# A change to a kernel

A Trainium2 kernel in raw Bass for eight cores. Each change is traced through the code before it is run; then its result is given, and at the end why.

## The inputs

From the reference program:

~~~python
D_MODEL = 1024
BATCH = 8
SEQ = 4096
DEPTH = 2
D_CONV = D_MODEL
CONV_WIDTH = 3
RET_HEADS = 4
RET_QK_DIM = 128
RET_V_DIM = 256
RET_QK = RET_HEADS * RET_QK_DIM
RET_V = RET_HEADS * RET_V_DIM
CHUNK = 128
ROPE_BASE = 10000.0
D_FF = 4 * D_MODEL
EPS = 1e-6
MAX_START = 1024
IN_SIZES = (D_CONV, D_CONV, D_CONV, RET_QK, RET_QK, RET_V, RET_V, D_MODEL, D_MODEL)
D_IN = 3 * D_CONV + 2 * RET_QK + 2 * RET_V + 2 * D_MODEL
def setup_inputs(seed: int = 0) -> dict:
    key = jax.random.key(seed)
    ks = jax.random.split(key, 14)
    f32 = jnp.float32
    def dense(k, fan_in, fan_out):
        return jax.random.normal(k, (DEPTH, fan_in, fan_out), f32) * (fan_in ** -0.5)
    def gain(k, shape):
        return 1.0 + 0.02 * jax.random.normal(k, shape, f32)
    x = jax.random.normal(ks[0], (BATCH, SEQ, D_MODEL), f32)
    start = jax.random.randint(ks[1], (BATCH, 1), 0, MAX_START, dtype=jnp.int32)
    positions = (start + jnp.arange(SEQ, dtype=jnp.int32)[None, :]).astype(jnp.int32)
    return {
        "x": x,
        "positions": positions,
        "norm_mix": gain(ks[2], (DEPTH, D_MODEL)),
        "w_in": dense(ks[3], D_MODEL, D_IN),
        "conv_w": jax.random.normal(ks[4], (DEPTH, CONV_WIDTH, D_CONV), f32) * (CONV_WIDTH ** -0.5),
        "w_conv_out": dense(ks[5], D_CONV, D_MODEL),
        "ret_norm": gain(ks[6], (DEPTH, RET_V)),
        "w_ret_out": dense(ks[7], RET_V, D_MODEL),
        "w_o": dense(ks[8], D_MODEL, D_MODEL),
        "norm_mlp": gain(ks[9], (DEPTH, D_MODEL)),
        "w_up": dense(ks[10], D_MODEL, D_FF),
        "w_down": dense(ks[11], D_FF, D_MODEL),
        "norm_final": gain(ks[12], (D_MODEL,)),
    }
~~~

## The kernel

This version passes the check below. Parts that the changes do not touch are left out, as marked.

~~~python
import numpy as np
from collections import deque
from contextlib import ExitStack
import concourse.bass as bass
import concourse.mybir as mybir
from concourse.bass_utils import run_bass_kernel_spmd
F32 = mybir.dt.float32
BF16 = mybir.dt.bfloat16
I32 = mybir.dt.int32
AF = mybir.ActivationFunctionType
ALU = mybir.AluOpType
PI = float(np.pi)
P = 128
T = 512
G = 4
D = 1024
L = 2
H = 4
EPS = 1e-6
NB = 4
NBLK = 38
CAST_AHEAD = 10
N_CAST_SEM = 12
O_CB, O_CC, O_CU, O_Q, O_K, O_V, O_G, O_GA, O_GB = 0, 1024, 2048, 3072, 3584, 4096, 5120, 6144, 7168
C_ID = 0
C_MASK = 128
C_DQ = 640
C_DK = 656
C_INVF = 672
C_MH = 736
NCONST = 740
GC4 = [float((1.0 - 2.0 ** (-5.0 - h)) ** 512.0) for h in range(4)]
PL = 48
P_NF = L * PL
NPAR = P_NF + 1024
B_CONVA, B_Q, B_K, B_V, B_CONVB, B_G, B_E, B_WO, B_MLP = 0, 3, 4, 5, 7, 10, 12, 20, 22
def layer_blocks():
    blocks = []
    chunks = []
    for c in range(8):
        chunks += [("w_in", 0, O_CC + c * 128, 128), ("w_in", 0, O_CU + c * 128, 128), ("w_in", 0, O_CB + c * 128, 128)]
    for j in range(3):
        blocks.append(chunks[4 * j:4 * j + 4])
    for off in (O_Q, O_K, O_V, O_V + 512):
        blocks.append([("w_in", 0, off, 512)])
    for j in range(3, 6):
        blocks.append(chunks[4 * j:4 * j + 4])
    for off in (O_G, O_G + 512):
        blocks.append([("w_in", 0, off, 512)])
    for c in range(8):
        blocks.append([("w_conv_out", 0, c * 128, 128), ("w_ret_out", 0, c * 128, 128),
                       ("w_in", 0, O_GA + c * 128, 128), ("w_in", 0, O_GB + c * 128, 128)])
    for cb in range(2):
        blocks.append([("w_o", 0, cb * 512, 512)])
    for hf in range(2):
        for j in range(4):
            blocks.append([("w_up", 0, (hf * 4 + j) * 512, 512)])
        for cb in range(2):
            for kg in range(2):
                blocks.append([("w_down", (hf * 16 + kg * 8) * 128, cb * 512, 512)])
    assert len(blocks) == NBLK
    return blocks
def conv_block(c, kind):
    n = 3 * (c % 4) + kind
    return (B_CONVA if c < 4 else B_CONVB) + n // 4, n % 4
class Count:
    def __init__(self, sem):
        self.sem = sem
        self.n = 0
        self.at = {}
    def mark(self, event, by=1):
        self.n += by
        self.at[event] = self.n
class Banks:
    def __init__(self):
        self.order = deque(range(8))
        self.turns = [0] * 8
        self.at = {}
    def take(self, group):
        b = self.order.popleft()
        t = self.turns[b]
        self.turns[b] += 1
        self.at[group] = (b, t)
        return b, t
    def put(self, b):
        self.order.append(b)
def pass_steps(it, l, ntiles):
    p = it * L + l
    s = []
# ... lines 90 to 94 left out
    if l == 0 and it + 1 < ntiles:
        s.append(("load_x", it + 1))
    s += [("q", p, g) for g in range(G)]
    s += [("k", p, g) for g in range(G)]
    s += [("v", p, vb, g) for vb in range(2) for g in range(G)]
    s += [("conv", p, c) for c in range(4, 8)]
    if l == L - 1 and it + 1 < ntiles:
        s.append(("pos", it + 1))
    fill = [("gp", p, gb, g) for gb in range(2) for g in range(G)]
    fill += [(k, p, c) for c in range(3) for k in ("ga", "yc", "gb")]
    order = ("A0 A1 f f B0 D0 U0 B1 C0 A2 f f D1 U1 B2 N0 C1 A3 f f D2 U2 B3 M0 N1 C2 f f "
             "D3 M1 N2 E0 C3 f f M2 N3 E1 U3 f f M3 E2 f f f f E3 f")
    for w in order.split():
        if w == "f":
            s.append(fill.pop(0))
        else:
            s.append(("ret" + w[0], p, int(w[1])))
    s += fill
    for c in range(8):
        if c >= 3:
            s += [("ga", p, c), ("yc", p, c), ("gb", p, c)]
        s.append(("yr", p, c))
    wo = [("wo", p, cb, g) for cb in range(2) for g in range(G)]
    raw = [("raw", p, g) for g in range(G)]
    tr2 = [("tr2", p, g) for g in range(G)]
    s += wo[:5] + [raw[0], wo[5], raw[1], tr2[0], wo[6], raw[2], tr2[1], wo[7], raw[3], tr2[2], tr2[3]]
    s.append(("stats2", p))
    for hf in range(2):
        s += [("up", p, hf, j) for j in range(16)]
# ... lines 124 to 138 left out
def build(ntiles=8):
    S_TOK = ntiles * T
    NP = ntiles * L
    nc = bass.Bass("TRN2", target_bir_lowering=False)
    x_d = nc.dram_tensor("x", [S_TOK, D], F32, kind="ExternalInput").ap()
    pos_d = nc.dram_tensor("pos", [1, S_TOK], I32, kind="ExternalInput").ap()
    cst_d = nc.dram_tensor("cst", [P, NCONST], F32, kind="ExternalInput").ap()
    par_d = nc.dram_tensor("par", [P, NPAR], F32, kind="ExternalInput").ap()
    wd = {
        "w_in": nc.dram_tensor("w_in", [L, D, 8192], F32, kind="ExternalInput").ap(),
        "w_conv_out": nc.dram_tensor("w_conv_out", [L, D, D], F32, kind="ExternalInput").ap(),
        "w_ret_out": nc.dram_tensor("w_ret_out", [L, D, D], F32, kind="ExternalInput").ap(),
        "w_o": nc.dram_tensor("w_o", [L, D, D], F32, kind="ExternalInput").ap(),
        "w_up": nc.dram_tensor("w_up", [L, D, 4096], F32, kind="ExternalInput").ap(),
        "w_down": nc.dram_tensor("w_down", [L, 4096, D], F32, kind="ExternalInput").ap(),
    }
    out_d = nc.dram_tensor("out", [S_TOK, D], F32, kind="ExternalOutput").ap()
    wbf_d = nc.dram_tensor("wbf", [L * NBLK * P, 4096], BF16).ap()
    LB = layer_blocks()
    NBF = L * NBLK
    NSTREAM = ntiles * L * NBLK
    steps = [s for it in range(ntiles) for l in range(L) for s in pass_steps(it, l, ntiles)]
    with ExitStack() as st:
        def sb(name, shape, dt):
            return st.enter_context(nc.sbuf_tensor("sb_" + name, shape, dt))
        def sem(name):
            return st.enter_context(nc.semaphore(name))
# ... lines 166 to 168 left out
        fm = sb("fm", [P, 32, T], BF16)
        x_sbs = [sb("x_sb%d" % i, [P, G, D], F32) for i in range(2)]
        xs_bf = [sb("xs%d" % i, [P, D], BF16) for i in range(2)]
        wring = [sb("wr%d" % i, [P, 4096], BF16) for i in range(NB)]
        scr = [sb("scr%d" % i, [P, T], F32) for i in range(6)]
        zbuf = [sb("zb%d" % i, [P, T + 2], F32) for i in range(2)]
# ... lines 175 to 195 left out
        rstd = sb("rstd", [P, G], F32)
        ssq2 = sb("ssq2", [P, G], F32)
        rstd2 = sb("rstd2", [P, G], F32)
        ps = [st.enter_context(nc.psum_tensor("bk%d" % i, [P, 512], F32)) for i in range(8)]
        maskT = cst[:, C_MASK:C_MASK + 512]
        mhalf = cst[:, C_MH:C_MH + 1]
        bank_full = [sem("bank_full%d" % i) for i in range(8)]
        bank_free = [sem("bank_free%d" % i) for i in range(8)]
        banks = Banks()
        bank = banks.at
        const_in = Count(sem("const_in"))
        param_in = Count(sem("param_in"))
        x_in = Count(sem("x_in"))
        pos_in = Count(sem("pos_in"))
        slot_full = [Count(sem("slot_full%d" % i)) for i in range(NB)]
        cast_done = [Count(sem("cast_done%d" % i)) for i in range(N_CAST_SEM)]
        out_done = [Count(sem("out_done%d" % i)) for i in range(2)]
        setup_done = Count(sem("setup_done"))
        ssq_done = Count(sem("ssq_done"))
        ms_done = Count(sem("ms_done"))
        rstd_done = Count(sem("rstd_done"))
        xs_done = Count(sem("xs_done"))
        ssq2_done = Count(sem("ssq2_done"))
        rstd2_done = Count(sem("rstd2_done"))
        posf_done = Count(sem("posf_done"))
        ang_step = Count(sem("ang_step"))
        trig_done = Count(sem("trig_done"))
        tab_done = Count(sem("tab_done"))
# ... lines 224 to 234 left out
        gn_done = Count(sem("gn_done"))
        nrm_done = Count(sem("nrm_done"))
        gated_done = Count(sem("gated_done"))
        merged_done = Count(sem("merged_done"))
        relu_done = Count(sem("relu_done"))
        sqp_done = Count(sem("sqp_done"))
        sqv_done = Count(sem("sqv_done"))
        fin_act = Count(sem("fin_act"))
        fin_dve = Count(sem("fin_dve"))
        def evac(eng, group):
            b, t = bank[group]
            return bank_free[b], t + 1
        last_use = {}
        def tensor_program():
            pe = nc.tensor
            fresh = set()
            def weights(i):
                slot = i % NB
                if i not in fresh:
                    fresh.add(i)
                    pe.wait_ge(slot_full[slot].sem, slot_full[slot].at[i])
                return wring[slot]
            def by_feature(group, w, quarter, src, halves=None):
                b, t = banks.take(group)
                if t:
                    pe.wait_ge(bank_free[b], t)
                for kc in range(8):
                    if halves is not None and kc % 4 == 0:
                        pe.wait_ge(*halves[kc // 4])
                    ins = pe.matmul(ps[b][:, :], lhsT=w[:, kc * 512 + quarter * P: kc * 512 + (quarter + 1) * P],
                                    rhs=fm[:, src + kc, :], start=(kc == 0), stop=(kc == 7))
                ins.then_inc(bank_full[b], 1)
                banks.put(b)
            def by_token(group, ws, src, g, halves=None):
                b, t = banks.take(group)
                if t:
                    pe.wait_ge(bank_free[b], t)
                n = 8 * len(ws)
                for i in range(n):
                    if halves is not None and i % (n // 2) == 0:
                        for h in halves[i // (n // 2)]:
                            pe.wait_ge(*h)
                    ins = pe.matmul(ps[b][:, :], lhsT=fm[:, src + i, g * P:(g + 1) * P],
                                    rhs=ws[i // 8][:, (i % 8) * 512:(i % 8 + 1) * 512], start=(i == 0), stop=(i == n - 1))
                ins.then_inc(bank_full[b], 1)
                banks.put(b)
            def to_features(group, src, half):
                b, t = banks.take(group)
                if t:
                    pe.wait_ge(bank_free[b], t)
                tp = ps[b][:].bitcast(BF16)
                for j in range(4):
                    c = half * 4 + j
                    ins = pe.transpose(out=tp[:, j * P:(j + 1) * P], in_=src[:, c * P:(c + 1) * P], identity=ident[:])
                ins.then_inc(bank_full[b], 1)
                banks.put(b)
            state_banks = [None, None]
            for s in steps:
# ... lines 293 to 303 left out
                elif kind in ("tr", "tr2"):
                    p, g = s[1:]
                    if p == 0 and g == 0 and kind == "tr":
                        pe.wait_ge(setup_done.sem, setup_done.at["ident"])
                    pe.wait_ge(xs_done.sem, xs_done.at[("raw" if kind == "tr2" else "pre", p, g)])
                    for half in range(2):
                        to_features((kind, p, g, half), xs_bf[g % 2], half)
                elif kind == "conv":
                    p, c = s[1:]
                    for k3 in range(3):
                        blk, quarter = conv_block(c, k3)
                        w = weights(p * NBLK + blk)
                        need = [evac(pe, ("tr", p, 3, 0)), evac(pe, ("tr", p, 3, 1))] if c == 0 and k3 == 0 else None
                        by_feature((("cc", "cu", "cb")[k3], p, c), w, quarter, 0, need)
# ... lines 318 to 361 left out
                elif kind == "retD":
                    p, g = s[1:]
                    for hp in range(2):
# ... lines 365 to 370 left out
                        for hh in range(2):
                            h = hp * 2 + hh
                            first = (g == 0 and hh == 0)
                            ins = pe.matmul(ps[b][:, hh * 256:(hh + 1) * 256], lhsT=kr[:, g, h * P:(h + 1) * P],
                                            rhs=v_bf[:, g, h * 256:(h + 1) * 256], start=first, stop=True,
                                            skip_group_check=(not first))
                        if g < G - 1:
                            ins.then_inc(qk_mm.sem, 1)
                            qk_mm.mark((p, g, hp))
                        else:
                            ins.then_inc(bank_full[b], 1)
                elif kind == "retC":
# ... lines 383 to 407 left out
                        banks.put(b)
                elif kind == "retU":
                    if s[2] == G - 1:
                        for hp in range(2):
                            banks.put(state_banks[hp][0])
                elif kind == "retE":
                    p, g = s[1:]
                    pe.wait_ge(gated_done.sem, gated_done.at[(p, g)])
                    for half in range(2):
                        to_features(("retE", p, g, half), gated[g % 2], half)
                elif kind in ("ga", "gb", "yc", "yr"):
                    p, c = s[1:]
                    w = weights(p * NBLK + B_E + c)
                    if kind == "yc":
                        if c == 0:
                            pe.wait_ge(*evac(pe, ("cb", p, 7)))
                        by_feature(s, w, 0, 8)
                    elif kind == "yr":
                        if c == 0:
                            pe.wait_ge(*evac(pe, ("retE", p, G - 1, 0)))
                            pe.wait_ge(*evac(pe, ("retE", p, G - 1, 1)))
                        by_feature(s, w, 1, 16)
                        last_use[p * NBLK + B_E + c] = s
                    else:
                        by_feature(s, w, 2 if kind == "ga" else 3, 0)
                elif kind == "wo":
                    p, cb, g = s[1:]
                    i = p * NBLK + B_WO + cb
                    w = weights(i)
                    need = None
                    if cb == 0 and g == 0:
                        need = [[(merged_done.sem, merged_done.at[(p, 3)])], [(merged_done.sem, merged_done.at[(p, 7)])]]
                    by_token(s, [w], 24, g, need)
                    last_use[i] = s
                elif kind == "up":
                    p, hf, j = s[1:]
                    i = p * NBLK + B_MLP + hf * 8 + j // 4
                    need = None
                    if hf == 0 and j == 0:
                        need = [evac(pe, ("tr2", p, 3, 0)), evac(pe, ("tr2", p, 3, 1))]
                    by_feature(s, weights(i), j % 4, 0, need)
                    last_use[i] = s
                elif kind == "down":
                    p, hf, cb, g = s[1:]
                    i = p * NBLK + B_MLP + hf * 8 + 4 + cb * 2
                    ws = [weights(i), weights(i + 1)]
                    need = None
                    if cb == 0 and g == 0:
                        need = [[(sqp_done.sem, sqp_done.at[(p, hf, 6)]), (sqv_done.sem, sqv_done.at[(p, hf, 7)])],
                                [(sqp_done.sem, sqp_done.at[(p, hf, 14)]), (sqv_done.sem, sqv_done.at[(p, hf, 15)])]]
                    by_token(s, ws, 8, g, need)
                    last_use[i] = last_use[i + 1] = s
                yield
        def scalar_program():
            act = nc.scalar
            for s in steps:
# ... lines 464 to 468 left out
                    angr = scr[1][:, :].rearrange("p (t n) -> p t n", t=2)
                    act.activation(out=sinb[:].rearrange("p g i -> p (g i)"), in_=angr[:, 0, :], func=AF.Sin).then_inc(
                        trig_done.sem, 1)
                    trig_done.mark((s[1], "sin"))
                    act.activation(out=cosb[:].rearrange("p g i -> p (g i)"), in_=angr[:, 1, :], func=AF.Sin).then_inc(
                        trig_done.sem, 1)
                    trig_done.mark((s[1], "cos"))
                elif kind in ("pre", "final"):
                    if kind == "pre":
                        p, g = s[1:]
                        it = p // L
                        if p % L == 0:
                            act.wait_ge(x_in.sem, x_in.at[it])
                        else:
                            act.wait_ge(*evac(act, ("down", p - 1, 1, 1, g)))
                    else:
                        it, g = s[1:]
                        act.wait_ge(*evac(act, ("down", it * L + L - 1, 1, 1, g)))
                    x_sb = x_sbs[it % 2]
                    if kind == "pre" and g >= 2:
                        b, t = bank[("tr", p, g - 2, 1)]
                        act.wait_ge(bank_full[b], t + 1)
                    elif kind == "pre" and p > 0:
                        b, t = bank[("tr2", p - 1, g + 2, 1)]
                        act.wait_ge(bank_full[b], t + 1)
# ... lines 494 to 503 left out
                    if kind == "pre":
                        act.activation(out=xs_bf[g % 2][:], in_=x_sb[:, g, :], func=AF.Copy, scale=rstd[:, g:g + 1]).then_inc(
                            xs_done.sem, 1)
                        xs_done.mark(s)
                    else:
                        k = out_done[g % 2]
                        if k.n:
                            act.wait_ge(k.sem, k.n)
# ... lines 512 to 514 left out
                elif kind == "raw":
                    p, g = s[1:]
                    act.wait_ge(*evac(act, ("wo", p, 1, g)))
                    if g >= 2:
                        b, t = bank[("tr2", p, g - 2, 1)]
                    else:
                        b, t = bank[("tr", p, g + 2, 1)]
                    act.wait_ge(bank_full[b], t + 1)
                    act.activation(out=xs_bf[g % 2][:], in_=x_sbs[p // L % 2][:, g, :], func=AF.Copy).then_inc(xs_done.sem, 1)
                    xs_done.mark(s)
                elif kind == "stats2":
                    p = s[1]
                    for g in range(G):
                        b, t = bank[("retE", p, 2 + g % 2, 1)]
                        act.wait_ge(bank_full[b], t + 1)
                        if g >= 2:
                            act.wait_ge(ssq2_done.sem, ssq2_done.at[(p, g - 2)])
                        act.activation(out=gated[g % 2][:], in_=x_sbs[p // L % 2][:, g, :], func=AF.Square,
                                       accum_out=ssq2[:, g:g + 1]).then_inc(ssq2_done.sem, 1)
                        ssq2_done.mark((p, g))
# ... lines 535 to 598 left out
                elif kind in ("ga", "gb"):
# ... lines 600 to 604 left out
                    elif c == 2:
                        act.wait_ge(*evac(act, ("gp", p, 1, 2 if kind == "ga" else 3)))
                    i = 2 * (c % 3) + (kind == "gb")
                    act.activation(out=scr[i][:], in_=ps[b][:, :], func=AF.Sigmoid).then_inc(bank_free[b], 1)
# ... lines 609 to 618 left out
                yield
        def vector_program():
            dve = nc.vector
            for l in range(L):
# ... lines 623 to 633 left out
            for s in steps:
# ... lines 635 to 643 left out
                elif kind == "tables":
# ... lines 645 to 683 left out
                    dve.wait_ge(ang_step.sem, ang_step.at[(it, "cos")])
                    dve.tensor_scalar(out=angr, in0=angr, scalar1=-PI, scalar2=PI, op0=ALU.max, op1=ALU.min).then_inc(ang_step.sem, 1)
                    ang_step.mark((it, "clamped"))
                    yield
# ... lines 688 to 826 left out
                elif kind == "retM":
# ... lines 828 to 835 left out
                    nrm_done.mark((p, g))
                elif kind in ("yc", "yr"):
                    p, c = s[1:]
                    i = 2 * (c % 3) + (kind == "yr")
                    b, t = bank[s]
                    dve.wait_ge(bank_full[b], t + 1)
                    dve.wait_ge(*evac(dve, ("ga" if kind == "yc" else "gb", p, c)))
                    dve.tensor_tensor(out=scr[i][:], in0=ps[b][:, :], in1=scr[i][:], op=ALU.mult).then_inc(bank_free[b], 1)
                elif kind == "wo":
                    p, cb, g = s[1:]
                    x_sb = x_sbs[p // L % 2]
                    b, t = bank[s]
                    dve.wait_ge(bank_full[b], t + 1)
# ... lines 849 to 857 left out
                elif kind == "down":
                    p, hf, cb, g = s[1:]
                    x_sb = x_sbs[p // L % 2]
                    b, t = bank[s]
                    dve.wait_ge(bank_full[b], t + 1)
                    if hf == 0 and cb == 0 and g == 0:
                        dve.wait_ge(rstd2_done.sem, rstd2_done.at[(p, "inv")])
                    if hf == 1 and g == 0 and cb == 0:
                        dve.wait_ge(*evac(dve, ("down", p, 0, 1, G - 1)))
                    dve.scalar_tensor_tensor(out=x_sb[:, g, cb * 512:(cb + 1) * 512], in0=ps[b][:, :], scalar=rstd2[:, g:g + 1],
                                             in1=x_sb[:, g, cb * 512:(cb + 1) * 512], op0=ALU.mult, op1=ALU.add).then_inc(bank_free[b], 1)
                yield
        def gpsimd_program():
            pool = nc.gpsimd
            cast = [0]
            def casts_up_to(n):
                while cast[0] <= min(n, NBF - 1):
                    sid = cast[0]
                    l, j = divmod(sid, NBLK)
                    done = cast_done[sid % N_CAST_SEM]
                    if done.n:
                        pool.wait_ge(done.sem, done.n)
                    off = 0
                    for (name, row0, col0, ncols) in LB[j]:
                        src = wd[name][l, row0:row0 + 8 * P, col0:col0 + ncols].rearrange("(kc p) c -> p kc c", p=P)
                        dst = wbf_d[sid * P:(sid + 1) * P, :].rearrange("p (kc c) -> p kc c", kc=8)[:, :, off:off + ncols]
                        pool.dma_start(out=dst, in_=src).then_inc(done.sem, 16)
                        done.mark(sid, 16)
                        off += ncols
                    cast[0] += 1
            casts_up_to(NB - 1 + CAST_AHEAD)
            yield
            for n, s in enumerate(steps):
                kind = s[0]
                for i in released.get(n, ()):
                    if i + NB < NBF:
                        casts_up_to(i + NB + CAST_AHEAD)
                if kind in ("pre", "final"):
                    g = s[2]
                    pool.wait_ge(ms_done.sem, ms_done.at[s])
                    pool.tensor_tensor(out=rstd[:, g:g + 1], in0=rstd[:, g:g + 1], in1=mhalf, op=ALU.pow).then_inc(rstd_done.sem, 1)
                    rstd_done.mark(s)
                elif kind == "conv":
                    p, c = s[1:]
                    if p == 0 and c == 0:
                        pool.wait_ge(setup_done.sem, setup_done.at["halo"])
                    z = zbuf[c % 2]
                    if p * 8 + c >= 2:
                        pp, cc = divmod(p * 8 + c - 2, 8)
                        pool.wait_ge(tap_done.sem, tap_done.at[(pp, cc, 0)])
                    if p >= L:
                        pool.wait_ge(halo_out.sem, (p - L) * 8 + c + 1)
                    pool.tensor_copy(out=z[:, 0:2], in_=halo[:, p % L, c, :]).then_inc(halo_in.sem, 1)
                    pool.wait_ge(*evac(pool, ("cu", p, c)))
                    pool.wait_ge(halo_in.sem, p * 8 + c + 1)
                    pool.tensor_copy(out=halo[:, p % L, c, :], in_=z[:, T:T + 2]).then_inc(halo_out.sem, 1)
                elif kind in ("q", "k"):
                    p, g = s[1:]
                    i = g % 2 * 2
                    pa = scr[i][:, :].rearrange("p (t h i) -> p t h i", t=2, h=H)
                    pb = scr[i + 1][:, :].rearrange("p (t h i) -> p t h i", t=2, h=H)
                    out4 = (qr if kind == "q" else kr)[:, g, :].rearrange("p (h t i) -> p h t i", h=H, t=2)
                    pool.wait_ge(*evac(pool, s))
                    pool.tensor_tensor(out=out4[:, :, 0, :], in0=pa[:, 0], in1=pb[:, 0], op=ALU.subtract)
                    pool.tensor_tensor(out=out4[:, :, 1, :], in0=pa[:, 1], in1=pb[:, 1], op=ALU.add).then_inc(rot_done.sem, 1)
                    rot_done.mark(s)
                elif kind == "retN":
                    p, g = s[1:]
                    pool.wait_ge(bn_step.sem, bn_step.at[(p, g, "var")])
                    pool.tensor_tensor(out=gn_r[g % 2][:], in0=gn_r[g % 2][:], in1=cst[:, C_MH:C_MH + 4], op=ALU.pow).then_inc(
                        gn_done.sem, 1)
                    gn_done.mark((p, g))
                elif kind == "retM":
                    p, g = s[1:]
                    pool.wait_ge(nrm_done.sem, nrm_done.at[(p, g)])
                    pool.wait_ge(*evac(pool, ("gp", p, 1, g)))
                    if g >= 2:
                        b, t = bank[("retE", p, g - 2, 1)]
                        pool.wait_ge(bank_full[b], t + 1)
                    elif p > 0:
                        pool.wait_ge(ssq2_done.sem, ssq2_done.at[(p - 1, G - 1)])
                    pool.tensor_tensor(out=gated[g % 2][:], in0=on32[g % 2][:], in1=gg_bf[:, g, :], op=ALU.mult).then_inc(
                        gated_done.sem, 1)
                    gated_done.mark((p, g))
                elif kind == "yr":
                    p, c = s[1:]
                    pool.wait_ge(*evac(pool, ("yc", p, c)))
                    pool.wait_ge(*evac(pool, ("yr", p, c)))
                    i = 2 * (c % 3)
                    pool.tensor_tensor(out=fm[:, 24 + c, :], in0=scr[i][:], in1=scr[i + 1][:], op=ALU.add).then_inc(merged_done.sem, 1)
                    merged_done.mark((p, c))
                elif kind == "up":
                    p, hf, j = s[1:]
                    if j % 2 == 0:
                        pool.wait_ge(*evac(pool, s))
                        pool.tensor_tensor(out=fm[:, 8 + j, :], in0=scr[j % 6][:], in1=scr[j % 6][:], op=ALU.mult).then_inc(
                            sqp_done.sem, 1)
                        sqp_done.mark((p, hf, j))
                yield
        def sync_program():
            sp = nc.sync
            def load(i):
                slot = slot_full[i % NB]
                sid = i % NBF
                done = cast_done[sid % N_CAST_SEM]
                sp.wait_ge(done.sem, done.at[sid])
                if i >= NB:
                    b, t = bank[last_use[i - NB]]
                    sp.wait_ge(bank_full[b], t + 1)
                    sp.wait_ge(slot.sem, slot.at[i - NB])
                sp.dma_start(out=wring[i % NB][:], in_=wbf_d[sid * P:(sid + 1) * P, :]).then_inc(slot.sem, 16)
                slot.mark(i, 16)
            def load_x(it):
                if it >= 2:
                    sp.wait_ge(fin_act.sem, fin_act.at[("final", it - 2, G - 1)])
                for g in range(G):
                    sp.dma_start(out=x_sbs[it % 2][:, g, :], in_=x_d[it * T + g * P:it * T + (g + 1) * P, :]).then_inc(x_in.sem, 16)
                x_in.mark(it, 16 * G)
            sp.dma_start(out=cst[:], in_=cst_d).then_inc(const_in.sem, 16)
            const_in.mark(0, 16)
            sp.dma_start(out=par[:], in_=par_d).then_inc(param_in.sem, 16)
            param_in.mark(0, 16)
            yield
            for i in range(NB):
                load(i)
            load_x(0)
            yield
            for n, s in enumerate(steps):
                kind = s[0]
                if kind == "load_x":
                    load_x(s[1])
                elif kind == "pos":
                    it = s[1]
                    if it > 0:
                        sp.wait_ge(posf_done.sem, posf_done.at[it - 1])
                    sp.dma_start(out=posi[:], in_=pos_d[:, it * T:(it + 1) * T]).then_inc(pos_in.sem, 16)
                    pos_in.mark(it, 16)
                elif kind == "final":
                    it, g = s[1:]
                    done = out_done[g % 2]
                    r0 = it * T + g * P
                    sp.wait_ge(fin_dve.sem, fin_dve.at[s])
                    sp.dma_start(out=out_d[r0:r0 + P, :], in_=on32[g % 2][:]).then_inc(done.sem, 16)
                    done.mark(s, 16)
                for i in released.get(n, ()):
                    if i + NB < NSTREAM:
                        load(i + NB)
                yield
            for done in out_done + cast_done + slot_full:
                sp.wait_ge(done.sem, done.n)
        released = {}
        for n, s in enumerate(steps):
            if s[0] == "conv":
                p, c = s[1:]
                for k3 in range(3):
                    blk, quarter = conv_block(c, k3)
                    if quarter == 3:
                        released.setdefault(n, []).append(p * NBLK + blk)
            elif s[0] in ("q", "k") and s[2] == G - 1:
                released[n] = [s[1] * NBLK + (B_Q if s[0] == "q" else B_K)]
            elif s[0] in ("v", "gp") and s[3] == G - 1:
                released[n] = [s[1] * NBLK + (B_V if s[0] == "v" else B_G) + s[2]]
            elif s[0] == "yr":
                released[n] = [s[1] * NBLK + B_E + s[2]]
            elif s[0] == "wo" and s[3] == G - 1:
                released[n] = [s[1] * NBLK + B_WO + s[2]]
            elif s[0] == "up" and s[3] % 4 == 3:
                released[n] = [s[1] * NBLK + B_MLP + s[2] * 8 + s[3] // 4]
            elif s[0] == "down" and s[4] == G - 1:
                i = s[1] * NBLK + B_MLP + s[2] * 8 + 4 + s[3] * 2
                released[n] = [i, i + 1]
        tensor, scalar, vector, gpsimd, sync = (tensor_program(), scalar_program(), vector_program(), gpsimd_program(),
                                                sync_program())
        next(sync)
        next(vector)
        next(gpsimd)
        next(sync)
        for s in steps:
# ... lines 1036 to 1056 left out
            elif s[0] == "retU" and s[2] == G - 1:
# ... lines 1058 to 1063 left out
                next(sync)
            else:
                next(tensor)
                next(scalar)
# ... lines 1068 to 1070 left out
        next(sync, None)
    return nc
def make_consts():
    c = np.zeros((P, NCONST), np.float64)
    c[:, C_ID:C_ID + 128] = np.eye(128)
# ... lines 1076 to 1086 left out
    return c.astype(np.float32)
def make_params(norm_mix, conv_w, ret_norm, norm_mlp, norm_final):
    p = np.zeros((P, NPAR), np.float32)
    for l in range(L):
        o = l * PL
        p[:, o + 0:o + 8] = np.asarray(norm_mix[l]).reshape(8, P).T
        p[:, o + 8:o + 16] = np.asarray(ret_norm[l]).reshape(8, P).T
        p[:, o + 16:o + 24] = np.asarray(norm_mlp[l]).reshape(8, P).T
        p[:, o + 24:o + 48] = np.asarray(conv_w[l]).reshape(3, 8, P).transpose(2, 1, 0).reshape(P, 24)
    p[:, P_NF:P_NF + D] = np.asarray(norm_final)[None, :]
    return p
_NC_CACHE = {}
def kernel(x, positions, norm_mix, w_in, conv_w, w_conv_out, ret_norm, w_ret_out, w_o, norm_mlp, w_up, w_down, norm_final):
    x = np.asarray(x, np.float32)
    B, S_, _ = x.shape
# ... lines 1102 to 1124 left out
~~~

## The check

Each version is built for the chip and then run in the instruction-level simulator with its race detector on. The run must end, and the outputs must be finite and agree with the reference within bounds. A version can fail by a data race, a semaphore race, a deadlock, NaN or inf, wrong values, a read of memory that it has not written, or a refusal by the build. The simulator fills memory that was never written with NaN and refuses most reads of bytes that still belong to an earlier tile.

## Change 1, to the kernel above

~~~diff
--- before.py
+++ after.py
@@ -19,8 +19,7 @@
 EPS = 1e-6
 NB = 4
 NBLK = 38
-CAST_AHEAD = 10
-N_CAST_SEM = 12
+KEEP_AT_ONCE = 2
 O_CB, O_CC, O_CU, O_Q, O_K, O_V, O_G, O_GA, O_GB = 0, 1024, 2048, 3072, 3584, 4096, 5120, 6144, 7168
 C_ID = 0
 C_MASK = 128
@@ -36,20 +35,20 @@
 B_CONVA, B_Q, B_K, B_V, B_CONVB, B_G, B_E, B_WO, B_MLP = 0, 3, 4, 5, 7, 10, 12, 20, 22
 def layer_blocks():
     blocks = []
-    chunks = []
-    for c in range(8):
-        chunks += [("w_in", 0, O_CC + c * 128, 128), ("w_in", 0, O_CU + c * 128, 128), ("w_in", 0, O_CB + c * 128, 128)]
-    for j in range(3):
-        blocks.append(chunks[4 * j:4 * j + 4])
-    for off in (O_Q, O_K, O_V, O_V + 512):
-        blocks.append([("w_in", 0, off, 512)])
-    for j in range(3, 6):
-        blocks.append(chunks[4 * j:4 * j + 4])
+    for half in range(2):
+        pieces = []
+        for pair in range(2):
+            for off in (O_CC, O_CU, O_CB):
+                pieces.append(("w_in", 0, off + (half * 2 + pair) * 256, 256))
+        blocks += [[pieces[2 * j], pieces[2 * j + 1]] for j in range(3)]
+        if half == 0:
+            for off in (O_Q, O_K, O_V, O_V + 512):
+                blocks.append([("w_in", 0, off, 512)])
     for off in (O_G, O_G + 512):
         blocks.append([("w_in", 0, off, 512)])
-    for c in range(8):
-        blocks.append([("w_conv_out", 0, c * 128, 128), ("w_ret_out", 0, c * 128, 128),
-                       ("w_in", 0, O_GA + c * 128, 128), ("w_in", 0, O_GB + c * 128, 128)])
+    for pair in range(4):
+        blocks.append([("w_conv_out", 0, pair * 256, 256), ("w_ret_out", 0, pair * 256, 256)])
+        blocks.append([("w_in", 0, O_GA + pair * 256, 256), ("w_in", 0, O_GB + pair * 256, 256)])
     for cb in range(2):
         blocks.append([("w_o", 0, cb * 512, 512)])
     for hf in range(2):
@@ -61,8 +60,11 @@
     assert len(blocks) == NBLK
     return blocks
 def conv_block(c, kind):
-    n = 3 * (c % 4) + kind
-    return (B_CONVA if c < 4 else B_CONVB) + n // 4, n % 4
+    n = 3 * (c % 4 // 2) + kind
+    return (B_CONVA if c < 4 else B_CONVB) + n // 2, n % 2 * 2 + c % 2
+def merge_block(c, kind):
+    n = ("yc", "yr", "ga", "gb").index(kind)
+    return B_E + c // 2 * 2 + n // 2, n % 2 * 2 + c % 2
 class Count:
     def __init__(self, sem):
         self.sem = sem
@@ -208,7 +210,7 @@
         x_in = Count(sem("x_in"))
         pos_in = Count(sem("pos_in"))
         slot_full = [Count(sem("slot_full%d" % i)) for i in range(NB)]
-        cast_done = [Count(sem("cast_done%d" % i)) for i in range(N_CAST_SEM)]
+        slot_kept = [Count(sem("slot_kept%d" % i)) for i in range(NB)]
         out_done = [Count(sem("out_done%d" % i)) for i in range(2)]
         setup_done = Count(sem("setup_done"))
         ssq_done = Count(sem("ssq_done"))
@@ -417,19 +419,20 @@
                         to_features(("retE", p, g, half), gated[g % 2], half)
                 elif kind in ("ga", "gb", "yc", "yr"):
                     p, c = s[1:]
-                    w = weights(p * NBLK + B_E + c)
+                    blk, quarter = merge_block(c, kind)
+                    w = weights(p * NBLK + blk)
+                    last_use[p * NBLK + blk] = s
                     if kind == "yc":
                         if c == 0:
                             pe.wait_ge(*evac(pe, ("cb", p, 7)))
-                        by_feature(s, w, 0, 8)
+                        by_feature(s, w, quarter, 8)
                     elif kind == "yr":
                         if c == 0:
                             pe.wait_ge(*evac(pe, ("retE", p, G - 1, 0)))
                             pe.wait_ge(*evac(pe, ("retE", p, G - 1, 1)))
-                        by_feature(s, w, 1, 16)
-                        last_use[p * NBLK + B_E + c] = s
+                        by_feature(s, w, quarter, 16)
                     else:
-                        by_feature(s, w, 2 if kind == "ga" else 3, 0)
+                        by_feature(s, w, quarter, 0)
                 elif kind == "wo":
                     p, cb, g = s[1:]
                     i = p * NBLK + B_WO + cb
@@ -869,29 +872,31 @@
                 yield
         def gpsimd_program():
             pool = nc.gpsimd
-            cast = [0]
-            def casts_up_to(n):
-                while cast[0] <= min(n, NBF - 1):
-                    sid = cast[0]
-                    l, j = divmod(sid, NBLK)
-                    done = cast_done[sid % N_CAST_SEM]
-                    if done.n:
-                        pool.wait_ge(done.sem, done.n)
-                    off = 0
-                    for (name, row0, col0, ncols) in LB[j]:
-                        src = wd[name][l, row0:row0 + 8 * P, col0:col0 + ncols].rearrange("(kc p) c -> p kc c", p=P)
-                        dst = wbf_d[sid * P:(sid + 1) * P, :].rearrange("p (kc c) -> p kc c", kc=8)[:, :, off:off + ncols]
-                        pool.dma_start(out=dst, in_=src).then_inc(done.sem, 16)
-                        done.mark(sid, 16)
-                        off += ncols
-                    cast[0] += 1
-            casts_up_to(NB - 1 + CAST_AHEAD)
+            def load_cast(i):
+                slot = slot_full[i % NB]
+                kept = slot_kept[i % NB]
+                if i >= NB:
+                    b, t = bank[last_use[i - NB]]
+                    pool.wait_ge(bank_full[b], t + 1)
+                    pool.wait_ge(slot.sem, slot.at[i - NB])
+                if i - NB in kept.at:
+                    pool.wait_ge(kept.sem, kept.at[i - NB])
+                l, j = divmod(i % NBF, NBLK)
+                off = 0
+                for (name, row0, col0, ncols) in LB[j]:
+                    src = wd[name][l, row0:row0 + 8 * P, col0:col0 + ncols].rearrange("(kc p) c -> p kc c", p=P)
+                    dst = wring[i % NB][:].rearrange("p (kc c) -> p kc c", kc=8)[:, :, off:off + ncols]
+                    pool.dma_start(out=dst, in_=src).then_inc(slot.sem, 16)
+                    slot.mark(i, 16)
+                    off += ncols
+            for i in range(NB):
+                load_cast(i)
             yield
             for n, s in enumerate(steps):
                 kind = s[0]
                 for i in released.get(n, ()):
-                    if i + NB < NBF:
-                        casts_up_to(i + NB + CAST_AHEAD)
+                    if cast_now(i + NB):
+                        load_cast(i + NB)
                 if kind in ("pre", "final"):
                     g = s[2]
                     pool.wait_ge(ms_done.sem, ms_done.at[s])
@@ -959,14 +964,23 @@
             def load(i):
                 slot = slot_full[i % NB]
                 sid = i % NBF
-                done = cast_done[sid % N_CAST_SEM]
-                sp.wait_ge(done.sem, done.at[sid])
-                if i >= NB:
-                    b, t = bank[last_use[i - NB]]
-                    sp.wait_ge(bank_full[b], t + 1)
-                    sp.wait_ge(slot.sem, slot.at[i - NB])
+                first = sid if kept_in(sid) == 0 else sid + NBF
+                kept = slot_kept[first % NB]
+                sp.wait_ge(kept.sem, kept.at[first])
+                b, t = bank[last_use[i - NB]]
+                sp.wait_ge(bank_full[b], t + 1)
+                sp.wait_ge(slot.sem, slot.at[i - NB])
                 sp.dma_start(out=wring[i % NB][:], in_=wbf_d[sid * P:(sid + 1) * P, :]).then_inc(slot.sem, 16)
                 slot.mark(i, 16)
+            def keep(i):
+                slot = slot_full[i % NB]
+                kept = slot_kept[i % NB]
+                sid = i % NBF
+                sp.wait_ge(slot.sem, slot.at[i])
+                if kept.n:
+                    sp.wait_ge(kept.sem, kept.n)
+                sp.dma_start(out=wbf_d[sid * P:(sid + 1) * P, :], in_=wring[i % NB][:]).then_inc(kept.sem, 16)
+                kept.mark(i, 16)
             def load_x(it):
                 if it >= 2:
                     sp.wait_ge(fin_act.sem, fin_act.at[("final", it - 2, G - 1)])
@@ -978,8 +992,6 @@
             sp.dma_start(out=par[:], in_=par_d).then_inc(param_in.sem, 16)
             param_in.mark(0, 16)
             yield
-            for i in range(NB):
-                load(i)
             load_x(0)
             yield
             for n, s in enumerate(steps):
@@ -1000,25 +1012,34 @@
                     sp.dma_start(out=out_d[r0:r0 + P, :], in_=on32[g % 2][:]).then_inc(done.sem, 16)
                     done.mark(s, 16)
                 for i in released.get(n, ()):
-                    if i + NB < NSTREAM:
+                    if cast_now(i) and kept_in(i % NBF) == i // NBF:
+                        keep(i)
+                    if NBF <= i + NB < NSTREAM and not cast_now(i + NB):
                         load(i + NB)
                 yield
-            for done in out_done + cast_done + slot_full:
+            for done in out_done + slot_kept + slot_full:
                 sp.wait_ge(done.sem, done.n)
+        def kept_in(sid):
+            return 0 if sid % KEEP_AT_ONCE == 0 else 1
+        def cast_now(i):
+            return i // NBF <= kept_in(i % NBF) and i < NSTREAM
         released = {}
         for n, s in enumerate(steps):
             if s[0] == "conv":
                 p, c = s[1:]
-                for k3 in range(3):
-                    blk, quarter = conv_block(c, k3)
-                    if quarter == 3:
-                        released.setdefault(n, []).append(p * NBLK + blk)
+                blk = p * NBLK + (B_CONVA if c < 4 else B_CONVB)
+                if c % 4 == 1:
+                    released[n] = [blk]
+                elif c % 4 == 3:
+                    released[n] = [blk + 1, blk + 2]
             elif s[0] in ("q", "k") and s[2] == G - 1:
                 released[n] = [s[1] * NBLK + (B_Q if s[0] == "q" else B_K)]
             elif s[0] in ("v", "gp") and s[3] == G - 1:
                 released[n] = [s[1] * NBLK + (B_V if s[0] == "v" else B_G) + s[2]]
             elif s[0] == "yr":
-                released[n] = [s[1] * NBLK + B_E + s[2]]
+                if s[2] % 2 == 1:
+                    i = s[1] * NBLK + B_E + s[2] - 1
+                    released[n] = [i, i + 1]
             elif s[0] == "wo" and s[3] == G - 1:
                 released[n] = [s[1] * NBLK + B_WO + s[2]]
             elif s[0] == "up" and s[3] % 4 == 3:
~~~

### Trace

1. The diff by hunks.
 - Constants: `CAST_AHEAD` and `N_CAST_SEM` go, `KEEP_AT_ONCE = 2` comes.
 - `layer_blocks`: conv blocks become two 256-column pieces; E blocks become (yc,yr) and (ga,gb) pairs.
 - `conv_block` and `merge_block`: new block and quarter indices.
 - Semaphores: `cast_done` (12) becomes `slot_kept` (4).
 - Tensor E steps: `last_use` set on every use, quarter from `merge_block`.
 - `load_cast`: gpsimd casts fp32 DRAM directly into `wring`, incrementing `slot_full`.
 - `load`: new waits. `keep`: `wring` to `wbf_d`, incrementing `slot_kept`.
 - Start of sync: the first four loads move to gpsimd. Sync loop: `keep`, then `load`.
 - `kept_in`, `cast_now`, and `released` for conv and yr.

2. Conv layout. For half 0 the pieces are CC0, CU0, CB0, CC1, CU1, CB1, so blocks 0, 1, 2 are [CC0,CU0], [CB0,CC1], [CU1,CB1]. `conv_block(1,1)`: n=1, block 0, quarter 2+1=3, which is the second 128 columns of CU0. `conv_block(2,0)`: n=3, block 1, quarter 2, which is CC1. `conv_block(7,2)`: n=5, block 7+2=9, quarter 3. All match. Block 0 ends at c=1, blocks 1 and 2 at c=3, and `released` names these steps. The conv `last_use` lines are left out; the last use of each block is still its quarter 3 (cu of c=1, cc of c=3, cb of c=3), so either a test on quarter 3 or setting it at every use gives the right name.

3. Merge layout. `merge_block(5,"gb")`: n=3, block 12+4+1=17, quarter 2+1=3; block 17 holds ga,gb columns 512..767, and quarter 3 is gb columns 640..767, chunk 5. Correct. The count of blocks is 6+4+2+8+2+16=38, so the assert holds.

4. Do four slots suffice for the merge? The fill runs ga, yc, gb for c=0..2, needing blocks 12 to 15. They load on the release of 8, 9 (conv c=7), 10 and 11 (the end of each gp half), all earlier. No step needs an unloaded block. Block 13 has `last_use` ("gb",p,1), whose group is in `bank` long before yr 1.

5. `load_cast` legality. It is a casting DMA from gpsimd, which the Trainium skill requires for a cast. For a block of two pieces the destination of each is `[128, 8, 256]` with dim 0 the partitions. Two pieces raise the slot semaphore by 32, and `at[i]` is the value after the second, so consumers wait for both. The marks of a slot go i, i+4, i+8 in step order, whichever engine loads. `cast_now` and `kept_in` are bound before the step loop calls them. The initial four calls use neither.

6. Who loads and who keeps? NBF=76, `ntiles`=8, NSTREAM=608. `kept_in` is 0 for even sid and 1 for odd. Stream 0..75: all by gpsimd, evens kept. Stream 76..151: odds by gpsimd and kept, evens by sync. From 152: all by sync. `load(76)` reads rows of sid 0 after waiting `kept.at[0]`; `load(153)` has first=77 and waits `kept.at[77]`. Every row read was written, and the read is ordered after the write.

7. Can gpsimd's new waits form a cycle? At a release step it waits for `bank_full` of a matmul group of that step or an earlier one. The tensor queue reaches that group from results of earlier steps, and gpsimd's own work for the step comes after. `keep(i)` needs only `slot.at[i]` and the previous keep of its slot. No cycle appears in the printed lines.

8. Is the slot protected while `keep` reads it? `keep(i)` is a DMA out of `wring[i % NB]` on sync's queue, so `load_cast`, which rewrites the slot from gpsimd, must wait for its completion. In `load_cast` the line is `if i - NB in kept.at: pool.wait_ge(kept.sem, kept.at[i - NB])`. It is emitted only if `keep(i - NB)` has already been generated. Both are generated at the same step n: gpsimd for `released[n]`, sync for the same list. If gpsimd is advanced before sync, the entry is absent and the wait is silently dropped, for example at `load_cast(4)` against `keep(0)`. The order of the two in the step loop is in left-out lines, so this site stays undecided.

9. The same question for sync's `load`. Its waits are `kept.at[first]`, `bank_full` of `last_use[i - NB]`, and `slot.at[i - NB]`. None names the keep of i-NB. When does a load follow a keep in one slot? At the release of 72: `cast_now(72)` is true, `kept_in(72)` is 0, 72//76 is 0, so `keep(72)` is issued, reading `wring[0]`. Then i+NB=76: 76//76=1 is above `kept_in(0)`=0, so `cast_now(76)` is false and `load(76)` is issued, writing `wring[0]`. It waits `slot_kept[0]` for `at[0]`=16. Slot 0 keeps 0, 4, ..., 72, nineteen keeps, so `at[72]`=304. The wait of 16 passed long before. `bank_full` orders the write after the matmuls, and `slot.at[72]` after the cast into the slot; neither covers the keep's read.

10. Does another wait bring the keep's end in? `keep(72)` itself waits for `kept.n`=288, which is keep 68. Nothing on sync between the two DMAs waits for 304. The Trainium skill's DMA page says two DMAs on one queue are not ordered and that the completion semaphore is the ordering an author has. It does say that a later descriptor's completion implies earlier reads finished in that engine's queue, but that speaks of completion, not of when the later write lands. So the read of `wring[0]` and the write to it are unordered. The pairs 74/78, 149/153 and 151/155 have the same shape. If the write wins, sid 72 in `wbf_d` holds mixed weights and later passes read them.

11. Remaining places. The closing wait covers `out_done + slot_kept + slot_full`, so the last keeps end. `keep` reads `wring` beside PE reads, which is harmless. `last_use` and `slot.at` for i-NB exist for every i from 76.

12. Weighing. Layout, indices, legality and waits for data close. The hazard of step 9 rests wholly on printed lines and occurs on every build with at least two tiles; step 8 may add the same hazard from `load_cast(4)` on. Both are an unordered DMA read and DMA write of one `wring` slot. The expected result is a data race report. The doubt left is whether the detector counts same-queue DMAs as ordered for a read followed by a write.

Verdict before the run: it fails with a data race (chance of passing: 13 in 100).

### Result

The version failed with a semaphore race.

~~~text
SemaphoreRace: Activation (I-112) waits for semaphore $118 x_in >= 64, which can be met by SP (I-60) (incremented it to 16), SP (I-61) (incremented it to 32), SP (I-62) (incremented it to 48), SP (I-63) (incremented it to 64) and also by SP (I-411) (incremented it to 80), SP (I-412) (incremented it to 96), SP (I-413) (incremented it to 112), SP (I-414) (incremented it to 128): on hardware the wait may pass after either.
~~~

## Trying a fix

Activation's first-tile wait is `x_in >= 64`. SP I-60 to I-63 are `load_x(0)`, counts 16 to 64; I-411 to I-414 are `load_x(1)`, counts 80 to 128. The old sync `load` waited for `bank_full` of conv matmuls, which need `xs_done`, before `load_x(1)`. The change gives stream blocks below 76 to gpsimd; what remains, `keep`, waits only for casts and keeps, so neither Activation's wait nor the first 64 precedes I-411. The repair must order each load after the counts of the one before; a wait in `load_x` does so for every tile. Step 8 of the trace holds too: gpsimd's rewrite of a slot needs its keep's count, computed independently of generator order (gpsimd likely advances first); the patch adds it at both writers.

~~~diff
--- before.py
+++ after.py
@@ -875,11 +875,9 @@
             def load_cast(i):
                 slot = slot_full[i % NB]
-                kept = slot_kept[i % NB]
                 if i >= NB:
                     b, t = bank[last_use[i - NB]]
                     pool.wait_ge(bank_full[b], t + 1)
                     pool.wait_ge(slot.sem, slot.at[i - NB])
-                if i - NB in kept.at:
-                    pool.wait_ge(kept.sem, kept.at[i - NB])
+                keep_done(pool, i - NB)
                 l, j = divmod(i % NBF, NBLK)
                 off = 0
@@ -968,4 +966,5 @@
                 kept = slot_kept[first % NB]
                 sp.wait_ge(kept.sem, kept.at[first])
+                keep_done(sp, i - NB)
                 b, t = bank[last_use[i - NB]]
                 sp.wait_ge(bank_full[b], t + 1)
@@ -983,4 +982,6 @@
                 kept.mark(i, 16)
             def load_x(it):
+                if it > 0:
+                    sp.wait_ge(x_in.sem, x_in.at[it - 1])
                 if it >= 2:
                     sp.wait_ge(fin_act.sem, fin_act.at[("final", it - 2, G - 1)])
@@ -1024,4 +1025,10 @@
         def cast_now(i):
             return i // NBF <= kept_in(i % NBF) and i < NSTREAM
+        def is_kept(i):
+            return i >= 0 and cast_now(i) and kept_in(i % NBF) == i // NBF
+        def keep_done(eng, i):
+            if is_kept(i):
+                n = sum(16 for k in range(i % NB, i + 1, NB) if is_kept(k))
+                eng.wait_ge(slot_kept[i % NB].sem, n)
         released = {}
         for n, s in enumerate(steps):
~~~

Each later `x_in` increment now follows the counts that earlier waits use. `keep_done` gives 16 for block 0, 304 for block 72 and 16 for block 77, matching the marks of `keep`. Gpsimd now waits for SP at a release step, but SP needs only earlier steps and that step's matmuls, so no cycle shows. The risks are a left-out order that closes one, or another ordering that the old SP weight waits supplied unseen. Chance of passing: 82 in 100.

The patched version stopped with an error in the simulator.

~~~text
RuntimeError: Attempt to update semaphore #120 slot_full0 but it's being used by a software dma
~~~

### A second try, on top of the first

The run shows the `x_in` race no longer reported; the first cause was not contradicted, and a fault it hid now stops the run. The message names `slot_full0`: a software DMA owns that semaphore when another update arrives. `load_cast` increments it from gpsimd, a software DMA, for blocks 0, 4 to 72. After 72 the printed `load(76)` adds to it from SP; `load(153)` would do likewise in slot 1. Before the change casts raised `cast_done` and SP loads raised `slot_full`; putting `load_cast` on `slot_full` mixed them. The repair needs one semaphore set per kind of DMA, so casts get `slot_cast`. `filled(i)` picks the one that block i raised, for PE, for `keep`, and for the rewrite after block i; the closing wait covers both.

~~~diff
--- before.py
+++ after.py
@@ -211,4 +211,5 @@
         pos_in = Count(sem("pos_in"))
         slot_full = [Count(sem("slot_full%d" % i)) for i in range(NB)]
+        slot_cast = [Count(sem("slot_cast%d" % i)) for i in range(NB)]
         slot_kept = [Count(sem("slot_kept%d" % i)) for i in range(NB)]
         out_done = [Count(sem("out_done%d" % i)) for i in range(2)]
@@ -255,5 +256,5 @@
                 if i not in fresh:
                     fresh.add(i)
-                    pe.wait_ge(slot_full[slot].sem, slot_full[slot].at[i])
+                    pe.wait_ge(filled(i).sem, filled(i).at[i])
                 return wring[slot]
             def by_feature(group, w, quarter, src, halves=None):
@@ -874,5 +875,5 @@
             pool = nc.gpsimd
             def load_cast(i):
-                slot = slot_full[i % NB]
+                slot = slot_cast[i % NB]
                 if i >= NB:
                     b, t = bank[last_use[i - NB]]
@@ -969,9 +970,9 @@
                 b, t = bank[last_use[i - NB]]
                 sp.wait_ge(bank_full[b], t + 1)
-                sp.wait_ge(slot.sem, slot.at[i - NB])
+                sp.wait_ge(filled(i - NB).sem, filled(i - NB).at[i - NB])
                 sp.dma_start(out=wring[i % NB][:], in_=wbf_d[sid * P:(sid + 1) * P, :]).then_inc(slot.sem, 16)
                 slot.mark(i, 16)
             def keep(i):
-                slot = slot_full[i % NB]
+                slot = filled(i)
                 kept = slot_kept[i % NB]
                 sid = i % NBF
@@ -1019,5 +1020,5 @@
                         load(i + NB)
                 yield
-            for done in out_done + slot_kept + slot_full:
+            for done in out_done + slot_kept + slot_cast + slot_full:
                 sp.wait_ge(done.sem, done.n)
         def kept_in(sid):
@@ -1025,4 +1026,6 @@
         def cast_now(i):
             return i // NBF <= kept_in(i % NBF) and i < NSTREAM
+        def filled(i):
+            return (slot_cast if cast_now(i) else slot_full)[i % NB]
         def is_kept(i):
             return i >= 0 and cast_now(i) and kept_in(i % NBF) == i // NBF
~~~

No printed semaphore is now raised by both kinds of DMA. A cast block's predecessor in its slot is always a cast, so `slot.at[i - NB]` in `load_cast` exists; at the handovers 72 to 76 and 149 to 153, `filled` names the cast count. Four semaphores are added where the change had freed eight. The risk left is a use of `slot_full` in a left-out line, or an ordering fault later than the point that stopped the run. Chance of passing: 85 in 100.

The patched version passed the check.

The run confirms that separate `slot_cast` counts end the semaphore clash, and it reports neither a race nor a cycle; it was not run on a chip. The patch cures the faults. `keep_done` was tested only with the rest, so no run proves it needed. `load_x(1)` can no longer be in flight with `load_x(0)`, and gpsimd waits for keeps. The first try said that the repair must order each load after the counts of the one before; ordering it after the wait for those counts would also have served. That gpsimd "likely advances first" guessed at left-out lines; the patch does not depend on it.

## Why change 1 failed

The rule for a wait for at least a count that DMAs raise: an increment that it did not count must be ordered after the wait, or after the increments that it counted. In the kernel, sync's weight loads supplied that order through their `bank_full` waits, since `load_x` waits only under `if it >= 2`.

A second rule showed in the next run: a semaphore that a software DMA raises may not also be updated by a hardware-queue load. Before change 1, gpsimd raised `cast_done` and sync raised `slot_full`, so the two kinds never met.

The Trainium skill's DMA page settles the chip for `x_in`: with two DMAs in flight on one semaphore, the later one's engine completions can fill the count before the earlier has landed. `x_sbs[0]` could be read stale, so a chip can be harmed (not run).

The trace in hindsight. No step visited `x_in`. Steps 1 and 6 recorded that the first loads move to gpsimd, but the waits that left sync with them were never listed. Step 11's "Remaining places" did not ask what else on SP relied on them, and step 12's statement that "waits for data close" is false: the wait on `x_in` does not. Its statement that legality closes is false too, for the reason that follows.

Step 5 noted that a slot's marks run in order "whichever engine loads", and did not ask whether both kinds of DMA may raise one semaphore. They may not, as the second run showed.

Step 9's arithmetic holds (19 keeps, 304 against a wait of 16), but no message reported the data race it forecast. Step 10 goes too far: within one queue of one DMA engine a later packet's write does come after an earlier packet's read. Only if a shared byte rode different engines in the two would the pair be unordered. Step 8's question rests on left-out lines; the patched version computes the count, so it no longer matters there. Step 8's site was not tested alone.

To carry over. When a change moves DMA loads off a queue, list the waits that leave with them, then recheck every semaphore the queue still increments: where two loads raise one count and a wait asks for the earlier one's count alone, the later one must be ordered after the wait for the earlier count, or after the increments which that wait counts, or the two need a semaphore each. Give loads from a software queue and from a hardware queue separate semaphores.
